# A change to a kernel

A Trainium2 kernel in Tile for eight cores. Each change is traced through the code before it is run; then its result is given, and at the end why.

## The inputs

From the reference program:

~~~python
D_MODEL = 1024
BATCH = 1
SEQ = 128
DEPTH = 1
DEC_BATCH = 1
DEC_SEQ = 1024
PAST_LEN = 128
GRID_W = 64
EPS = 1e-6
D_SSD = 2 * D_MODEL
SSD_HEADDIM = 64
SSD_HEADS = D_SSD // SSD_HEADDIM
SSD_STATE = 128
SSD_GROUPS = 4
SSD_CONV = 3
SSD_CHUNK = 128
BC_W = SSD_GROUPS * SSD_STATE
CONV_CH = D_SSD + 2 * BC_W
D_SGU = D_MODEL
SGU_CHUNK = 128
SGU_GROUP_DIM = 128
SGU_GROUPS = D_SGU // SGU_GROUP_DIM
D_FF = 2816
FFN_CONV = 3
SPLIT_Z = D_SSD
SPLIT_XBC = SPLIT_Z + CONV_CH
SPLIT_DT = SPLIT_XBC + 2 * SSD_HEADS
SPLIT_U = SPLIT_DT + D_SGU
SPLIT_V = SPLIT_U + D_SGU
SPLIT_GA = SPLIT_V + D_MODEL
IN_COLS = SPLIT_GA + D_MODEL
kernel_name = "hybrid_ssd_sgu_convffn_flow_step"
_first_inputs = setup_float32
_narrow_inputs = setup_float32
~~~

The reference program's inputs, by name, type and shape, before any split over the cores:

~~~text
x_prompt: bfloat16 [1, 128, 1024]
x_sample: bfloat16 [1, 1024, 1024]
state_ssd_fwd: bfloat16 [1, 1, 32, 64, 128]
state_ssd_bwd: bfloat16 [1, 1, 32, 64, 128]
c: bfloat16 [1, 1024]
c_ctx: bfloat16 [1024]
w_mod: bfloat16 [1, 1024, 6144]
b_mod: bfloat16 [1, 6144]
norm_mix_pre: bfloat16 [1, 1024]
norm_mix_post: bfloat16 [1, 1024]
norm_ffn_pre: bfloat16 [1, 1024]
norm_ffn_post: bfloat16 [1, 1024]
w_in: bfloat16 [1, 1024, 9280]
ssd_conv_w: bfloat16 [1, 3, 3072]
ssd_conv_b: bfloat16 [1, 3072]
ssd_a_log: bfloat16 [1, 2, 32]
ssd_dt_bias: bfloat16 [1, 2, 32]
ssd_d: bfloat16 [1, 32]
ssd_norm: bfloat16 [1, 2048]
sgu_norm_w: bfloat16 [1, 1024]
sgu_norm_b: bfloat16 [1, 1024]
sgu_w: bfloat16 [1, 8, 128, 128]
sgu_b: bfloat16 [1, 8, 128]
w_branch_ssd: bfloat16 [1, 2048, 1024]
w_branch_sgu: bfloat16 [1, 1024, 1024]
w_out: bfloat16 [1, 1024, 1024]
ffn_w_up: bfloat16 [1, 1024, 5632]
ffn_conv_w: bfloat16 [1, 3, 3, 5632]
ffn_conv_b: bfloat16 [1, 5632]
ffn_w_down: bfloat16 [1, 2816, 1024]
~~~

## The kernel

This version passes the check below. Parts that the changes do not touch are left out, as marked.

~~~python
import ml_dtypes
import numpy as np
import concourse.bass as bass
from concourse import mybir
F32 = mybir.dt.float32
BF = mybir.dt.bfloat16
AF = mybir.ActivationFunctionType
ALU = mybir.AluOpType
GROUPS = [list(range(8))]
ALL8 = ("core_a", "core_b", "hbm")
EPS = 1e-6
NSLOT = 3
def input_shard_spec():
    return {
        "x_prompt": (None, ALL8, None),
        "x_sample": (None, ALL8, None),
        "state_ssd_fwd": (None, None, ALL8, None, None),
        "state_ssd_bwd": (None, None, ALL8, None, None),
        "w_mod": (None, None, ALL8),
        "b_mod": (None, ALL8),
        "ssd_a_log": (None, None, ALL8),
        "ssd_dt_bias": (None, None, ALL8),
        "ssd_d": (None, ALL8),
    }
def _consts():
    k = np.arange(128)[:, None]
    i = np.arange(128)[None, :]
    ident = (k == i)
    tf = (k <= i)
    tb = (k >= i)
# ... lines 31 to 44 stand in the diff
        tc.tile_pool(name="wk", bufs=2) as wk,
        tc.tile_pool(name="wp", bufs=NSLOT) as wp,
        tc.tile_pool(name="psp", bufs=8, space=bass.MemoryType.PSUM) as psp,
    ):
        def P32(name):
            return psp.tile([128, 512], F32, name=name, tag="ps")
        def P16(name):
# ... lines 52 to 129 stand in the diff
        sy.dma_start(out=sgwp[:], in_=ins["sgu_w"][0, :, bass.ds(pid * 16, 16), :].rearrange("g i j -> i g j"))
        sgb = C([1, 8, 144], BF, "sgb")
        sy.dma_start(out=sgb[0:1, :, 0:128], in_=ins["sgu_b"][0:1, :, :])
        sy.dma_start(out=sgb[0:1, :, 128:144], in_=ins["sgu_b"][0:1, :, bass.ds(pid * 16, 16)])
        lnw = C([128, 1024], BF, "lnw", tag="o1")
        lnb = C([128, 1024], BF, "lnb", tag="o2")
        sy.dma_start(out=lnw[:], in_=ins["sgu_norm_w"][0, :].partition_broadcast(128))
        sy.dma_start(out=lnb[:], in_=ins["sgu_norm_b"][0, :].partition_broadcast(128))
# ... lines 138 to 146 stand in the diff
            return w
        w_in2 = w_in[0, :, :]
        wV = [whalf(w_in2, 8, V0 + 512 * i, "wV%d" % i) for i in range(2)]
# ... lines 150 to 174 stand in the diff
            xpv = xps[:, 0:576].rearrange("p (k c) -> p k c", k=4)
            for kk in range(4):
                k = 4 * hf + kk
# ... lines 178 to 199 stand in the diff
                incs = [cc.remote_dma_broadcast_einops(d, a, remote_sem=cc.sems[i], repeat="R p f -> S p R f") for i, (d, a) in enumerate(zip(dst, src))]
                for i, d in enumerate(dst):
                    cc.wait_inc(cc.sems[i], incs[i], acquire=[d])
        def alltoall(dst, src):
            with tc.collective(replica_groups=GROUPS, shared_outs=[dst], sems=1) as cc:
                inc = cc.remote_dma_broadcast_einops(dst, src, remote_sem=cc.sems[0], rearrange="R p S f -> S p R f")
                cc.wait_inc(cc.sems[0], inc, acquire=[dst])
        allgather([mall[:]], [mown[:].rearrange("p j c -> p (j c)")])
# ... lines 208 to 222 stand in the diff
            ks = slice(4 * hf, 4 * hf + 4)
            for c, cs, n in ((1, slice(0, 128), 128), (0, slice(128, 144), 16)):
                v.tensor_tensor(xn[:, ks, cs], xn[:, ks, cs], bc(g1[:, c, ks], n), ALU.mult)
                v.tensor_tensor(hown[:, ks, cs], xn[:, ks, cs], bc(modv(0, c)[:, ks], n), ALU.add)
        allgather([h[:].rearrange("p r k c -> p r (k c)") for h in hall],
                  [hown[:, 4 * i:4 * i + 4, :].rearrange("p k c -> p (k c)") for i in range(2)])
        def expand(m, name, gv=None):
            o = C([128, 8, 144], BF, name)
            for c, cs, n in ((1, slice(0, 128), 128), (0, slice(128, 144), 16)):
                src = gv[:, c, :] if gv is not None else modv(m, c)
                g.tensor_copy(o[:, :, cs], bc(src, n))
            return o
        hp = C([128, 8, 128], BF, "hp")
        for i in range(2):
            v.tensor_copy(hp[:, 4 * i:4 * i + 4, :].rearrange("p k (r c) -> p k r c", c=16), hall[i][:, :, :, 128:144].rearrange("p r k c -> p k r c"))
        def hcols(hset, k, q):
            hx = hset[k // 4]
            if q < 2:
                return hx[:, 4 * q:4 * q + 4, k % 4, 0:128]
            return hx[:, :, k % 4, 128:144]
# ... lines 243 to 245 left out
        QN = (512, 512, 128)
        def pview(ap, q):
            return ap[:, 0:QN[q]].rearrange("p (a b) -> p a b", b=(128 if q < 2 else 16))
        rps = P32("rps")
        t.matmul(rps[:, 0:16], lhsT=ones[0:1, :], rhs=srow[:], start=True, stop=True)
# ... lines 251 to 253 left out
        s.activation(Aneg[:], brow[:, 8:16], AF.Exp)
        v.tensor_scalar(Aneg[:], Aneg[:], -1.0, None, ALU.mult)
        dps = P32("dps")
        for c in range(9):
            for k in range(8):
                t.matmul(dps[:, 8 * c:8 * c + 8], lhsT=hchunk(hall, k, c), rhs=wssd[:, k, 768:776], start=(k == 0), stop=(k == 7))
        dtr = C([128, 2, 9, 4], F32, "dtr")
        for d in range(2):
            v.tensor_tensor(dtr[:, d], dps[:, 0:72].rearrange("p (c d h) -> p d c h", c=9, d=2)[:, d], bc(brow[:, 4 * d:4 * d + 4], 9, 1), ALU.add)
        dab = C([128, 72], F32, "dab")
        dtf = dtr[:].rearrange("p d c h -> p (d c h)")
        v.scalar_tensor_tensor(dab[:], dtf, -1.0, dtf, ALU.mult, ALU.max)
        s.activation(dab[:], dab[:], AF.Exp, scale=-1.0)
        s.activation(dab[:], dab[:], AF.Ln, bias=1.0)
        dt = C([128, 2, 9, 4], F32, "dt")
        v.scalar_tensor_tensor(dt[:].rearrange("p d c h -> p (d c h)"), dtf, 0.0, dab[:], ALU.max, ALU.add)
        a = C([128, 2, 9, 4], F32, "a")
        for d in range(2):
            v.tensor_tensor(a[:, d], dt[:, d], bc(Aneg[:, 4 * d:4 * d + 4], 9, 1), ALU.mult)
        aps = P32("aps")
        a2 = a[:].rearrange("p d c h -> p d (c h)")
        t.matmul(aps[:, 0:36], lhsT=Tf32, rhs=a2[:, 0, :], start=True, stop=True)
        t.matmul(aps[:, 36:72], lhsT=Tb32, rhs=a2[:, 1, :], start=True, stop=True)
        t.matmul(aps[:, 72:144], lhsT=ones32, rhs=a[:].rearrange("p d c h -> p (d c h)"), start=True, stop=True)
        acs = C([128, 72], F32, "acs")
        v.tensor_copy(acs[:], aps[:, 0:72])
        wdec = C([128, 2, 9, 4], F32, "wdec")
        wdf = wdec[:].rearrange("p d c h -> p (d c h)")
        v.tensor_tensor(wdf, aps[:, 72:144], acs[:], ALU.subtract)
        s.activation(wdf, wdf, AF.Exp)
# ... lines 284 to 300 stand in the diff
        def evac(o, i):
            ev[0] += 1
            if ev[0] % 2:
# ... lines 304 to 333 stand in the diff
                t.transpose(tp[:, 128 * j:128 * j + 128], xbc[:, j, cs], ident)
            evac(xB[:, c, :], tp[:, 0:384])
            xw = wk.tile([128, 2, 4, 64], BF, name="xw")
            x4 = xB[:, c, 0:256].rearrange("p (h e) -> p h e", h=4)
            v.tensor_tensor(xw[:], bc(x4, 2, 1), bc(wdec[:, :, c, :], 64, 3), ALU.mult)
            sp = P32("sp")
            if c < 8:
                t.matmul(sp[:], lhsT=xB[:, c, 256:384], rhs=xw[:].rearrange("p d h e -> p (d h e)"), start=True, stop=True)
                s.copy(Sall[:, c].rearrange("p d e -> p (d e)"), sp[:])
            else:
                for d in range(2):
                    for tl in range(2):
# ... lines 346 to 365 stand in the diff
            cs = slice(128 * c, 128 * c + 128)
            R = wk.tile([128, 2, 4, 128], BF, name="R")
            for d, T, eng in ((0, Tf, v), (1, Tb, g)):
                eng.tensor_tensor(R[:, d], bc(T, 4, 1), bc(a[:, d, c, :], 128, 2), ALU.mult)
            cbp = P32("cbp")
            t.matmul(cbp[:, 0:128], lhsT=xbc[:, 2, cs], rhs=xbc[:, 3, cs], start=True, stop=True)
            CB = wk.tile([128, 2, 128], BF, name="CB")
            v.tensor_tensor(CB[:], bc(cbp[:, 0:128], 2, 1), TfTb.rearrange("p (d i) -> p d i", d=2), ALU.mult)
            Dp = P32("Dp")
            Rf = R[:].rearrange("p d h i -> p d (h i)")
# ... lines 376 to 382 stand in the diff
            x4 = xB[:, c, 0:256].rearrange("p (h e) -> p h e", h=4)
            g.tensor_tensor(xd[:], bc(x4, 2, 1), bc(dt[:, :, c, :], 64, 3), ALU.mult)
            if c < 8:
                CE = wk.tile([128, 2, 4, 128], BF, name="CE")
# ... lines 387 to 393 stand in the diff
            nmm = 4 if c < 8 else 2
            for tl in range(2):
                for i in range(nmm):
                    for hh in range(2):
                        h = 2 * tl + hh
                        o = ypv[64 * hh:64 * hh + 64, tl, :]
                        d = i % 2
                        if i < 2:
                            l, r = xd[:, d, h, :], M[:, d, h, :]
                        else:
                            l, r = H[:, c, d, 64 * h:64 * h + 64], CE[:, d, h, :]
                        t.matmul(o, lhsT=l, rhs=r, start=(i == 0), stop=(i == nmm - 1))
            y1 = wk.tile([128, 2, 128], BF, name="y1")
            for tl in range(2):
                v.scalar_tensor_tensor(y1[:, tl, :], xbc[:, tl, cs], Dcol[:, tl:tl + 1], ypv[:, tl, :], ALU.mult, ALU.add)
            if c < 8:
                v.tensor_tensor(ysend[:, c, :, 0:128], y1[:], zs[:, :, cs], ALU.mult)
            else:
                v.tensor_tensor(ysend[:, :, :, 128:144].rearrange("p s t i -> p t s i"), y1[:].rearrange("p t (s i) -> p t s i", s=8),
                                zs[:, :, cs].rearrange("p t (s i) -> p t s i", s=8), ALU.mult)
        alltoall(yall.rearrange("p r t i -> p r (t i)"), ysend.rearrange("p r t i -> p r (t i)"))
        hst2 = C([128, 2, 8, 256], BF, "hst2", tag="A1")
        hstall = [hst2[:, d] for d in range(2)]
        allgather(hstall, [hst[:, d].rearrange("p t n -> p (t n)") for d in range(2)])
        for d in range(2):
# ... lines 419 to 427 stand in the diff
        gw2e = expand(5, "gw2e", gw2)
        sgT = C([128, 8, 144], BF, "sgT")
        for hf in range(2):
            tp = P16("sgp")
            tv = tp[:, 0:576].rearrange("p (k c) -> p k c", k=4)
            for kk in range(4):
                gg = 4 * hf + kk
                t.transpose(tv[:, kk, 0:128], sgw[:, gg, :], ident)
                t.transpose(tv[:, kk, 128:144], sgwp[:, gg, :], ident[0:16, 0:16])
            v.tensor_copy(sgT[:, 4 * hf:4 * hf + 4, :], tv)
        def ln_v(lhs, name):
            vps = [P32("vps%d" % i) for i in range(2)]
            st6 = C([128, 2, 6], F32, name + "st")
# ... lines 441 to 447 left out
            v.tensor_scalar(rv[:], mv[:, 1:2], EPS, None, ALU.add)
            g.tensor_tensor(rv[:], rv[:], half[:, 0:1], ALU.pow)
            vn = C([128, 1024], BF, name, tag=name)
            for i in range(2):
                v.tensor_scalar(vn[:, 512 * i:512 * i + 512], vps[i][:], mv[:, 0:1], rv[:], ALU.subtract, ALU.mult)
            v.tensor_tensor(vn[:], vn[:], lnw[:], ALU.mult)
            v.tensor_tensor(vn[:], vn[:], lnb[:], ALU.add)
# ... lines 455 to 457 left out
        def tok_proj(w, fn):
            for j0 in range(0, 8, 3):
                n = min(3, 8 - j0)
                ps = P32("tk")
                pv = ps[:, 0:144 * n].rearrange("p (j c) -> p j c", c=144)
                for j in range(n):
                    for k in range(8):
                        t.matmul(pv[:, j, :], lhsT=w[(j0 + j) // 4][:, k, 128 * ((j0 + j) % 4):128 * ((j0 + j) % 4) + 128], rhs=hown[:, k, :], start=(k == 0), stop=(k == 7))
                fn(j0, n, pv)
        uT = C([128, 8, 144], BF, "uT", tag="t1")
        tok_proj(wU, lambda j0, n, pv: v.tensor_copy(uT[:, j0:j0 + n, :], pv))
        ysg = C([128, 8, 144], BF, "ysg", tag="t3")
        for j0 in range(0, 8, 3):
            n = min(3, 8 - j0)
            ps = P32("sps")
            pv = ps[:, 0:144 * n].rearrange("p (j c) -> p j c", c=144)
            for j in range(n):
                gg = j0 + j
                t.matmul(pv[:, j, :], lhsT=ones[0:1, :], rhs=sgb[0:1, gg, :], start=True, stop=False)
                t.matmul(pv[:, j, 0:128], lhsT=vns[:, 128 * gg:128 * gg + 128], rhs=sgT[:, gg, 0:128], start=False, stop=False)
                t.matmul(pv[:, j, 128:144], lhsT=vnp[:, 128 * gg:128 * gg + 128], rhs=sgT[:, gg, 128:144], start=False, stop=True)
# ... lines 479 to 492 stand in the diff
            ps = P32("bgp")
            pv = ps[:, 0:144 * n].rearrange("p (j c) -> p j c", c=144)
# ... lines 495 to 509 stand in the diff
            ps = P32("bsp")
            pv = ps[:, 0:144 * n].rearrange("p (j c) -> p j c", c=144)
            for j in range(n):
                for k in range(16):
                    t.matmul(pv[:, j, :], lhsT=wSS[(j0 + j) // 2][:, k, 128 * ((j0 + j) % 2):128 * ((j0 + j) % 2) + 128], rhs=yw[:, k, :], start=(k == 0), stop=(k == 15))
            v.tensor_tensor(m1[:, j0:j0 + n, :], pv, ga[:, j0:j0 + n, :], ALU.mult)
            v.tensor_tensor(m1[:, j0:j0 + n, :], m1[:, j0:j0 + n, :], m2[:, j0:j0 + n, :], ALU.add)
        mix = C([128, 8, 144], BF, "mix", tag="t1")
        sq1 = C([128, 8, 144], BF, "sq1", tag="sq")
        for j0 in range(0, 8, 3):
            n = min(3, 8 - j0)
            ps = P32("mxp")
            pv = ps[:, 0:144 * n].rearrange("p (j c) -> p j c", c=144)
            for j in range(n):
                for k in range(8):
# ... lines 525 to 544 stand in the diff
        for q in range(3):
            n = 128 if q < 2 else 96
            for r0 in range(0, 8, 4):
                w = wslot("wd%d%d" % (q, r0))[:].rearrange("p (r n) -> p r n", r=4)
                for r1 in range(0, 4, 2):
# ... lines 550 to 565 stand in the diff
        for q in (2,):
            g.memset(gs[q][96:128, :, :], 0.0)
        def grid(u_):
            return u_[:, 0:1188].rearrange("p (r c) -> p r c", c=66)
        for tl in range(3):
            n = 128 if tl < 2 else 96
# ... lines 572 to 578 stand in the diff
                    for k in range(8):
                        t.matmul(pview(ps[0:n, :], q), lhsT=wup[:, k, c0:c0 + n], rhs=hcols(h2all, k, q), start=(k == 0), stop=(k == 7))
                    if q < 2:
# ... lines 582 to 597 stand in the diff
                        s.activation(gel[0:n, cs], ps[0:n, 0:QN[q]], AF.Gelu_apprx_tanh, bias=bcol)
                    else:
                        o = gs[tl][0:n, 4 * q:4 * q + 4, 0:128] if q < 2 else gs[tl][0:n, :, 128:144]
                        v.scalar_tensor_tensor(o, pview(ps[0:n, :], q), bcol, pview(gel[0:n, OFF[q]:OFF[q] + 512], q) if q < 2 else gel[0:n, 1024:1152].rearrange("p (a b) -> p a b", b=16), ALU.add, ALU.mult)
            alltoall(gall[tl], gs[tl][:])
        fps = [P32("fps%d" % i) for i in range(3)]
        for q in range(3):
# ... lines 605 to 607 left out
                    o = fps[j // 3][:, 144 * (j % 3):144 * (j % 3) + 144]
                    t.matmul(o, lhsT=wd[2 * q + r // 4][0:n, r % 4, 128 * j:128 * j + 128], rhs=gall[q][0:n, r, :],
                             start=(q == 0 and r == 0 and j % 3 == 0), stop=(q == 2 and r == 7), skip_group_check=True)
        sq3 = C([128, 8, 144], BF, "sq3", tag="sq")
        ff = C([128, 8, 144], BF, "ff", tag="t3")
        for b in range(3):
            n = min(3, 8 - 3 * b)
# ... lines 615 to 622 stand in the diff
        for k in range(8):
            t.transpose(op[:, 128 * k:128 * k + 128], ff[:, k, 0:128], ident)
            t.transpose(op2[0:16, 128 * k:128 * k + 128], ff[:, k, 128:144], ident)
        of = C([128, 1024], BF, "of", tag="o1")
        ofp = C([16, 1024], BF, "ofp", tag="o2")
        v.tensor_copy(of[:], op[:])
        s.copy(ofp[:], op2[0:16, :])
        oall = [C([128, 8, 512], BF, "oall%d" % i, tag="hall%d" % i) for i in range(2)]
        oallp = C([16, 8, 1024], BF, "oallp", tag="SH")
        allgather([oall[0][:], oall[1][:], oallp[:]], [of[:, 0:512], of[:, 512:1024], ofp[:]])
        for i in range(2):
            sy.dma_start(out=outs[1][0, :, 512 * i:512 * i + 512].rearrange("(r p) f -> p r f", p=128), in_=oall[i][:])
        nc.scalar.dma_start(out=outs[0][0, :, :].rearrange("(r p) f -> p r f", p=16), in_=oallp[:])
~~~

## The check

Each version is built for the chip and then run in the instruction-level simulator with its race detector on. The run must end, and the outputs must be finite and agree with the reference within bounds. A version can fail by a data race, a semaphore race, a deadlock, NaN or inf, wrong values, a read of memory that it has not written, or a refusal by the build. The simulator fills memory that was never written with NaN and refuses most reads of bytes that still belong to an earlier tile. Tile gives a tile its slot at its first write; tiles of one tag take their slots in the order in which the code first writes them, while other ready work may be reordered; a deadlock over slots is found when the kernel is built.

## Change 1, to the kernel above

~~~diff
--- before.py
+++ after.py
@@ -31,14 +31,16 @@
     uf = (k > i)
     ub = (k < i)
     ones = np.ones((128, 128))
-    return np.concatenate([ident, tf, tb, uf, ub, ones], axis=1)
+    sel = [(k == 32 * c + i % 32) & (i < 96) for c in range(4)]
+    mask = (k % 32 == i[:, 0:32])
+    return np.concatenate([ident, tf, tb, uf, ub, ones, *sel, mask], axis=1)
 def kernel(tc, ins, outs):
     nc = tc.nc
     v, s, g, t, sy = nc.vector, nc.scalar, nc.gpsimd, nc.tensor, nc.sync
     cst = _consts()
     cb_d = nc.inline_tensor(cst.astype(ml_dtypes.bfloat16), name="cst_bf")
-    cf_d = nc.inline_tensor(cst[:, [*range(128, 384), *range(640, 768)]].astype(np.float32), name="cst_f32")
-    pid = sy.partition_id()
+    cf_d = nc.inline_tensor(cst[:, [*range(128, 384), *range(640, 768), *range(0, 128)]].astype(np.float32), name="cst_f32")
+    pid = nc.partition_id()
     grp = pid // 2
     with (
         tc.tile_pool(name="cp", bufs=1) as cp,
@@ -52,78 +54,82 @@
             return psp.tile([128, 1024], BF, name=name, tag="ps")
         def C(shape, dt, name, **kw):
             return cp.tile(shape, dt, name=name, **kw)
-        cb = C([128, 768], BF, "cb")
+        cb = C([128, 1312], BF, "cb")
         sy.dma_start(out=cb[:], in_=cb_d[:, :])
         ident, Tf, Tb, Uf, Ub, ones = (cb[:, 128 * i:128 * (i + 1)] for i in range(6))
         TfTb = cb[:, 128:384]
+        sel = [cb[:, 768 + 128 * c:768 + 128 * c + 96] for c in range(4)]
+        msk = cb[0:96, 1280:1312]
+        prowA = C([32, 128], BF, "prowA")
+        prow = C([64, 128], BF, "prow")
+        prow2 = C([64, 128], BF, "prow2")
+        v.memset(prowA[:], 0.0)
+        v.memset(prow[:], 0.0)
+        v.memset(prow2[:], 0.0)
+        def rows(dst, r0, src, eng=sy):
+            n = src.shape[0]
+            eng.dma_start(out=dst[r0:r0 + n, 0:src.shape[1]], in_=src)
+        def vec(name, w=128):
+            ap = ins[name]
+            ap = ap[0, :] if len(ap.shape) == 2 else ap[:]
+            return ap.rearrange("(k p) -> k p", p=w)
+        rows(prowA, 0, vec("c_ctx"))
+        rows(prowA, 8, vec("c"))
+        rows(prowA, 16, vec("norm_mix_pre"))
+        rows(prowA, 24, vec("b_mod"))
         xs_in = C([128, 1024], BF, "xs_in", tag="o1")
         xp_in = C([16, 1024], BF, "xp_in", tag="o2")
         sy.dma_start(out=xs_in[:], in_=ins["x_sample"][0, :, :])
         sy.dma_start(out=xp_in[:], in_=ins["x_prompt"][0, :, :])
-        prow = C([128, 128], BF, "prow")
-        prow2 = C([128, 128], BF, "prow2")
-        g.memset(prow[:], 0.0)
-        g.memset(prow2[:], 0.0)
-        def rows(dst, r0, src):
-            n = src.shape[0]
-            sy.dma_start(out=dst[r0:r0 + n, 0:src.shape[1]], in_=src)
-        def vec(name, w=128):
-            ap = ins[name]
-            ap = ap[0, :] if len(ap.shape) == 2 else ap[:]
-            return ap.rearrange("(k p) -> k p", p=w)
-        rows(prow, 0, vec("c_ctx"))
-        rows(prow, 8, vec("c"))
-        rows(prow, 16, vec("norm_mix_pre"))
-        rows(prow, 48, vec("b_mod"))
-        wmod = C([128, 8, 768], BF, "wmod", tag="A1")
+        wmod = C([128, 8, 768], BF, "wmod", tag="SH")
         for kk in range(0, 8, 2):
             sy.dma_start(out=wmod[:, kk:kk + 2, :], in_=ins["w_mod"][0, 128 * kk:128 * (kk + 2), :].rearrange("(k p) n -> p k n", p=128))
-        rows(prow, 24, vec("norm_mix_post"))
-        rows(prow, 32, vec("norm_ffn_pre"))
-        rows(prow, 40, vec("norm_ffn_post"))
-        rows(prow, 54, vec("ssd_norm"))
-        cwt, cbt = ins["ssd_conv_w"], ins["ssd_conv_b"]
-        for tap in range(3):
-            rows(prow, 70 + 2 * tap, cwt[0, tap, bass.ds(pid * 256, 256)].rearrange("(k p) -> k p", p=128))
-        rows(prow, 76, cwt[0, :, bass.ds(grp * 128 + 2048, 128)])
-        rows(prow, 79, cwt[0, :, bass.ds(grp * 128 + 2560, 128)])
-        rows(prow, 82, cbt[0, bass.ds(pid * 256, 256)].rearrange("(k p) -> k p", p=128))
-        rows(prow, 84, cbt[0:1, bass.ds(grp * 128 + 2048, 128)])
-        rows(prow, 85, cbt[0:1, bass.ds(grp * 128 + 2560, 128)])
         srow = C([1, 16], BF, "srow")
-        sy.dma_start(out=srow[0:1, 0:8], in_=ins["ssd_dt_bias"][0:1, :, :].rearrange("o d h -> o (d h)"))
-        sy.dma_start(out=srow[0:1, 8:16], in_=ins["ssd_a_log"][0:1, :, :].rearrange("o d h -> o (d h)"))
-        cf = C([128, 384], F32, "cf")
-        sy.dma_start(out=cf[:], in_=cf_d[:, :])
-        Tf32, Tb32, ones32 = cf[:, 0:128], cf[:, 128:256], cf[:, 256:384]
+        s.dma_start(out=srow[0:1, 0:8], in_=ins["ssd_dt_bias"][0:1, :, :].rearrange("o d h -> o (d h)"))
+        s.dma_start(out=srow[0:1, 8:16], in_=ins["ssd_a_log"][0:1, :, :].rearrange("o d h -> o (d h)"))
+        cf = C([128, 512], F32, "cf")
         w_in = ins["w_in"]
         wssd = C([128, 8, 776], BF, "wssd", tag="wssd")
         def win(c0, n):
             return w_in[0, :, bass.ds(c0, n) if not isinstance(c0, int) else slice(c0, c0 + n)].rearrange("(k p) n -> p k n", p=128)
         sy.dma_start(out=wssd[:, :, 768:772], in_=win(pid * 4 + 5120, 4))
         sy.dma_start(out=wssd[:, :, 772:776], in_=win(pid * 4 + 5152, 4))
+        sy.dma_start(out=wssd[:, :, 256:512], in_=win(pid * 256 + 2048, 256))
         sy.dma_start(out=wssd[:, :, 512:640], in_=win(grp * 128 + 4096, 128))
         sy.dma_start(out=wssd[:, :, 640:768], in_=win(grp * 128 + 4608, 128))
-        sy.dma_start(out=wssd[:, :, 256:512], in_=win(pid * 256 + 2048, 256))
         sy.dma_start(out=wssd[:, :, 0:256], in_=win(pid * 256, 256))
-        h0 = C([128, 4, 128], BF, "h0")
-        sy.dma_start(out=h0[:, 0:2, :], in_=ins["state_ssd_fwd"][0, 0, :, :, :].rearrange("(t a) p n -> (a p) t n", a=2))
-        sy.dma_start(out=h0[:, 2:4, :], in_=ins["state_ssd_bwd"][0, 0, :, :, :].rearrange("(t a) p n -> (a p) t n", a=2))
+        sy.dma_start(out=cf[:], in_=cf_d[:, :])
+        Tf32, Tb32, ones32, id32 = (cf[:, 128 * i:128 * i + 128] for i in range(4))
+        cwt, cbt = ins["ssd_conv_w"], ins["ssd_conv_b"]
+        for tap in range(3):
+            rows(prow, 40 + 2 * tap, cwt[0, tap, bass.ds(pid * 256, 256)].rearrange("(k p) -> k p", p=128), s)
+        rows(prow, 46, cwt[0, :, bass.ds(grp * 128 + 2048, 128)], s)
+        rows(prow, 49, cwt[0, :, bass.ds(grp * 128 + 2560, 128)], s)
+        rows(prow, 52, cbt[0, bass.ds(pid * 256, 256)].rearrange("(k p) -> k p", p=128), s)
+        rows(prow, 54, cbt[0:1, bass.ds(grp * 128 + 2048, 128)], s)
+        rows(prow, 55, cbt[0:1, bass.ds(grp * 128 + 2560, 128)], s)
+        rows(prow, 0, vec("norm_mix_post"), s)
+        rows(prow, 8, vec("norm_ffn_pre"), s)
+        rows(prow, 16, vec("norm_ffn_post"), s)
+        rows(prow, 24, vec("ssd_norm"), s)
         Dcol = C([128, 2], BF, "Dcol")
         for a in range(2):
             for tt in range(2):
                 hh = 2 * tt + a
-                sy.dma_start(out=Dcol[64 * a:64 * a + 64, tt:tt + 1], in_=ins["ssd_d"][0, hh:hh + 1].partition_broadcast(64))
+                s.dma_start(out=Dcol[64 * a:64 * a + 64, tt:tt + 1], in_=ins["ssd_d"][0, hh:hh + 1].partition_broadcast(64))
+        h0 = C([128, 4, 128], BF, "h0")
+        sy.dma_start(out=h0[:, 0:2, :], in_=ins["state_ssd_fwd"][0, 0, :, :, :].rearrange("(t a) p n -> (a p) t n", a=2))
+        sy.dma_start(out=h0[:, 2:4, :], in_=ins["state_ssd_bwd"][0, 0, :, :, :].rearrange("(t a) p n -> (a p) t n", a=2))
         fcw = ins["ffn_conv_w"]
         for hf in range(2):
             base = 2816 * hf
             w9 = fcw[0, :, :, bass.ds(pid * 352 + base, 352)].rearrange("a b c -> (a b) c")
             for q in range(2):
-                rows(prow2, 27 * hf + 9 * q, w9[:, 128 * q:128 * q + 128])
-            rows(prow2, 27 * hf + 18, w9[:, 256:352])
+                rows(prow2, 27 * hf + 9 * q, w9[:, 128 * q:128 * q + 128], g)
+            rows(prow2, 27 * hf + 18, w9[:, 256:352], g)
             b1 = ins["ffn_conv_b"][0:1, bass.ds(pid * 352 + base, 352)]
-            rows(prow2, 54 + 3 * hf, b1[:, 0:256].rearrange("o (k p) -> (o k) p", p=128))
-            rows(prow2, 54 + 3 * hf + 2, b1[:, 256:352])
+            rows(prow2, 54 + 3 * hf, b1[:, 0:256].rearrange("o (k p) -> (o k) p", p=128), g)
+            rows(prow2, 54 + 3 * hf + 2, b1[:, 256:352], g)
         sgw = C([128, 8, 128], BF, "sgw", tag="vns")
         sy.dma_start(out=sgw[:], in_=ins["sgu_w"][0, :, :, :].rearrange("g i j -> i g j"))
         sgwp = C([16, 8, 128], BF, "sgwp", tag="vnp")
@@ -138,9 +144,10 @@
         U0, V0, GA0, GB0 = 5184, 6208, 7232, 8256
         def wslot(name):
             return wp.tile([128, 4096], BF, name=name, tag="w")
-        def whalf(src, K, c0, name):
+        def whalf(src, K, c0, name, tag=None):
             n = 4096 // K
-            w = wslot(name)[:].rearrange("p (k n) -> p k n", k=K)
+            w = wslot(name) if tag is None else C([128, 4096], BF, name, tag=tag)
+            w = w[:].rearrange("p (k n) -> p k n", k=K)
             st = K // 2
             for kk in range(0, K, st):
                 sy.dma_start(out=w[:, kk:kk + st, :], in_=src[128 * kk:128 * (kk + st), c0:c0 + n].rearrange("(k p) n -> p k n", p=128))
@@ -150,25 +157,32 @@
         wU = [whalf(w_in2, 8, U0 + 512 * i, "wU%d" % i) for i in range(2)]
         wGA = [whalf(w_in2, 8, GA0 + 512 * i, "wGA%d" % i) for i in range(2)]
         wGB = [whalf(w_in2, 8, GB0 + 512 * i, "wGB%d" % i) for i in range(2)]
-        wSG = [whalf(ins["w_branch_sgu"][0, :, :], 8, 512 * i, "wSG%d" % i) for i in range(2)]
+        wSG = [whalf(ins["w_branch_sgu"][0, :, :], 8, 512 * i, "wSG%d" % i, "wssd" if i == 0 else None) for i in range(2)]
         wSS = [whalf(ins["w_branch_ssd"][0, :, :], 16, 256 * i, "wSS%d" % i) for i in range(4)]
-        wWO = [whalf(ins["w_out"][0, :, :], 8, 512 * i, "wWO%d" % i) for i in range(2)]
-        half = C([128, 144], F32, "half")
+        half = C([128, 2], F32, "half")
         v.memset(half[:], -0.5)
-        def rsqrt_mean(ps_ap, n, name, cols=144):
-            var = C([128, cols], F32, name + "_v", tag="var%d" % cols)
-            v.tensor_scalar(var[:], ps_ap, 1.0 / n, EPS, ALU.mult, ALU.add)
-            r = C([128, cols], F32, name)
-            g.tensor_tensor(r[:], var[:], half[:, 0:cols], ALU.pow)
-            return r
+        def rsqrt_mean(sq, nk, n, name, sc=1.0):
+            ps = P32("sumps")
+            for cols, cnt, o in ((slice(0, 128), 128, 0), (slice(128, 144), 16, 1)):
+                for k in range(nk):
+                    t.matmul(ps[0:cnt, o:o + 1], lhsT=sq[:, k, cols], rhs=ones[:, 0:1], start=(k == 0), stop=(k == nk - 1))
+            r = C([128, 2], F32, name)
+            v.memset(r[:], 1.0)
+            for cnt, o in ((128, 0), (16, 1)):
+                v.tensor_scalar(r[0:cnt, o:o + 1], ps[0:cnt, o:o + 1], sc / n, EPS, ALU.mult, ALU.add)
+            g.tensor_tensor(r[:], r[:], half[:], ALU.pow)
+            rb = P32("rbps")
+            t.matmul(rb[:, 0:128], lhsT=r[:, 0:1].to_broadcast([128, 128]), rhs=id32, start=True, stop=True)
+            t.matmul(rb[:, 128:144], lhsT=r[0:16, 1:2].to_broadcast([16, 128]), rhs=id32[0:16, 0:16], start=True, stop=True)
+            return rb[:, 0:144]
         def bc(ap, n, pos=2):
             return ap.unsqueeze(pos).to_broadcast([*ap.shape[:pos], n, *ap.shape[pos:]])
         pps = P16("pps")
-        t.transpose(pps[:, 0:128], prow[:], ident)
-        pc = C([128, 128], F32, "pc")
-        v.tensor_copy(pc[:], pps[:, 0:128])
+        t.transpose(pps[:, 0:32], prowA[:], ident[0:32, 0:32])
+        pcA = C([128, 32], F32, "pcA")
+        v.tensor_copy(pcA[:], pps[:, 0:32])
         csil = C([128, 2, 8], BF, "csil")
-        s.activation(csil[:], pc[:, 0:16].rearrange("p (c k) -> p c k", c=2), AF.Silu)
+        s.activation(csil[:], pcA[:, 0:16].rearrange("p (c k) -> p c k", c=2), AF.Silu)
         xT = C([128, 8, 144], BF, "xT")
         for hf in range(2):
             xps = P16("xps")
@@ -178,22 +192,17 @@
                 t.transpose(xpv[:, kk, 0:128], xs_in[:, 128 * k:128 * k + 128], ident)
                 t.transpose(xpv[:, kk, 128:144], xp_in[:, 128 * k:128 * k + 128], ident[0:16, 0:16])
             s.copy(xT[:, 4 * hf:4 * hf + 4, :], xpv)
-        def ones_sum(sq, n):
-            ps = P32("sumps")
-            for k in range(n):
-                t.matmul(ps[:, 0:144], lhsT=ones, rhs=sq[:, k, :], start=(k == 0), stop=(k == n - 1))
-            return ps[:, 0:144]
         sq0 = C([128, 8, 144], BF, "sq0", tag="sq")
         v.tensor_tensor(sq0[:], xT[:], xT[:], ALU.mult)
-        rs0 = rsqrt_mean(ones_sum(sq0, 8), 1024, "rs0")
+        rs0 = rsqrt_mean(sq0, 8, 1024, "rs0")
         xn = C([128, 8, 144], BF, "xn", tag="t1")
-        v.tensor_tensor(xn[:], xT[:], bc(rs0[:], 8, 1), ALU.mult)
+        v.tensor_tensor(xn[:], xT[:], bc(rs0, 8, 1), ALU.mult)
         mps = P32("mps")
         for j in range(6):
             for k in range(8):
                 t.matmul(mps[:, 2 * j:2 * j + 2], lhsT=wmod[:, k, 128 * j:128 * j + 128], rhs=csil[:, :, k], start=(k == 0), stop=(k == 7))
         mown = C([128, 6, 2], F32, "mown")
-        v.tensor_tensor(mown[:], mps[:, 0:12].rearrange("p (j c) -> p j c", c=2), bc(pc[:, 48:54], 2), ALU.add)
+        v.tensor_tensor(mown[:], mps[:, 0:12].rearrange("p (j c) -> p j c", c=2), bc(pcA[:, 24:30], 2), ALU.add)
         mall = C([128, 8, 12], F32, "mall")
         def allgather(dst, src):
             with tc.collective(replica_groups=GROUPS, shared_outs=[d for d in dst], sems=len(dst)) as cc:
@@ -208,15 +217,15 @@
         mt = mall[:].rearrange("p r (j c) -> p (r j) c", c=2)
         def modv(m, c):
             return mt[:, 8 * m:8 * m + 8, c]
-        def gain(m, wcol, plus1, name):
+        def gain(m, wc, plus1, name, sc=1.0):
             o = C([128, 2, 8], F32, name)
             for c in range(2):
                 if plus1:
-                    v.scalar_tensor_tensor(o[:, c, :], modv(m, c), 1.0, pc[:, wcol:wcol + 8], ALU.add, ALU.mult)
+                    v.scalar_tensor_tensor(o[:, c, :], modv(m, c), 1.0, wc, ALU.add, ALU.mult)
                 else:
-                    v.tensor_tensor(o[:, c, :], modv(m, c), pc[:, wcol:wcol + 8], ALU.mult)
+                    v.scalar_tensor_tensor(o[:, c, :], modv(m, c), sc, wc, ALU.mult, ALU.mult)
             return o
-        g1 = gain(1, 16, True, "g1")
+        g1 = gain(1, pcA[:, 16:24], True, "g1")
         hown = C([128, 8, 144], BF, "hown")
         hall = [C([128, 8, 4, 144], BF, "hall%d" % i, tag="hall%d" % i) for i in range(2)]
         for hf in range(2):
@@ -284,17 +293,21 @@
         v.tensor_tensor(wdf, wdf, dt[:].rearrange("p d c h -> p (d c h)"), ALU.mult)
         cdec = C([128, 2, 9, 4], F32, "cdec")
         s.activation(cdec[:].rearrange("p d c h -> p (d c h)"), aps[:, 72:144], AF.Exp)
+        ppsB = P16("ppsB")
+        t.transpose(ppsB[:, 0:64], prow[:], ident[0:64, 0:64])
+        pc = C([128, 64], F32, "pc")
+        v.tensor_copy(pc[:], ppsB[:, 0:64])
         dg1 = C([128, 4, 3, 128], BF, "dg1")
         for tl in range(4):
             for tap in range(3):
-                col = 70 + 2 * tap + tl if tl < 2 else 76 + 3 * (tl - 2) + tap
+                col = 40 + 2 * tap + tl if tl < 2 else 46 + 3 * (tl - 2) + tap
                 v.tensor_scalar(dg1[:, tl, tap, :], ident, pc[:, col:col + 1], None, ALU.mult)
         pre = C([128, 4, 1156], BF, "pre", tag="pre")
         for c0 in (0, 1025, 1155):
             n = 2 if c0 == 1025 else 1
             v.memset(pre[:, :, c0:c0 + n], 0.0)
         xbc = C([128, 4, 1152], BF, "xbc", tag="xbc")
-        zs = C([128, 2, 1152], BF, "zs")
+        zs = C([128, 2, 1152], BF, "zs", tag="zs")
         PRE0 = (1, 513, 1027)
         OFF = (0, 512, 1024)
         ev = [0]
@@ -304,30 +317,37 @@
                 v.tensor_copy(o, i)
             else:
                 s.copy(o, i)
-        for tl, c0 in ((0, 256), (1, 384), (2, 512), (3, 640)):
-            for q in range(3):
-                ps = P32("pj")
-                for k in range(8):
-                    t.matmul(pview(ps, q), lhsT=wssd[:, k, c0:c0 + 128], rhs=hcols(hall, k, q), start=(k == 0), stop=(k == 7))
-                evac(pre[:, tl, PRE0[q]:PRE0[q] + QN[q]], ps[:, 0:QN[q]])
-            for q in range(3):
-                ps = P32("cv")
-                for tap in range(3):
-                    o = PRE0[q] - 1 + tap
-                    t.matmul(ps[:, 0:QN[q]], lhsT=dg1[:, tl, tap, :], rhs=pre[:, tl, o:o + QN[q]], start=(tap == 0), stop=(tap == 2))
-                col = 82 + tl
-                s.activation(xbc[:, tl, OFF[q]:OFF[q] + QN[q]], ps[:, 0:QN[q]], AF.Silu, bias=pc[:, col:col + 1])
-        for tl in range(2):
-            for q in range(3):
-                ps = P32("pz")
-                for k in range(8):
-                    t.matmul(pview(ps, q), lhsT=wssd[:, k, 128 * tl:128 * tl + 128], rhs=hcols(hall, k, q), start=(k == 0), stop=(k == 7))
-                s.activation(zs[:, tl, OFF[q]:OFF[q] + QN[q]], ps[:, 0:QN[q]], AF.Silu)
         xB = C([128, 9, 384], BF, "xB", tag="xB")
         SH = C([128, 2, 8, 2, 256], BF, "SH", tag="SH")
         Sall, H = SH[:, 0], SH[:, 1]
         hst = C([128, 2, 2, 128], BF, "hst")
-        for c in [8, *range(8)]:
+        hps = P16("hps")
+        for j in range(4):
+            t.transpose(hps[:, 128 * j:128 * j + 128], h0[:, j, :], ident)
+        hcur = C([128, 2, 256], F32, "hcur")
+        v.tensor_copy(hcur[:].rearrange("p d e -> p (d e)"), hps[:, 0:512])
+        last_silu = [None]
+        def recur(d, c, last=False):
+            v.tensor_copy(H[:, c, d, :], hcur[:, d, :])
+            if last:
+                return
+            h4 = hcur[:, d, :].rearrange("p (h e) -> p h e", h=4)
+            v.tensor_tensor(h4, h4, bc(cdec[:, d, c, :], 64, 2), ALU.mult)
+            v.tensor_tensor(hcur[:, d, :], hcur[:, d, :], Sall[:, c, d, :], ALU.add)
+        def proj(c0, q, fn):
+            ps = P32("pj")
+            for k in range(8):
+                t.matmul(pview(ps, q), lhsT=wssd[:, k, c0:c0 + 128], rhs=hcols(hall, k, q), start=(k == 0), stop=(k == 7))
+            fn(ps[:, 0:QN[q]])
+        def conv(tl, pieces, o):
+            ps = P32("cv")
+            c = 0
+            for p0, n in pieces:
+                for tap in range(3):
+                    t.matmul(ps[:, c:c + n], lhsT=dg1[:, tl, tap, :], rhs=pre[:, tl, p0 - 1 + tap:p0 - 1 + tap + n], start=(tap == 0), stop=(tap == 2))
+                c += n
+            last_silu[0] = s.activation(xbc[:, tl, o:o + c], ps[:, 0:c], AF.Silu, bias=pc[:, 52 + tl:53 + tl])
+        def state(c):
             tp = P16("tp")
             cs = slice(128 * c, 128 * c + 128)
             for j in range(3):
@@ -346,20 +366,35 @@
                         o = 128 * (2 * d + tl)
                         t.matmul(sp[:, o:o + 128], lhsT=xw[:, d, 2 * tl:2 * tl + 2, :].rearrange("p h e -> p (h e)"), rhs=xB[:, c, 256:384], start=True, stop=True)
                 v.tensor_copy(hst[:].rearrange("p d t n -> p (d t n)"), sp[:])
-        hps = P16("hps")
-        for j in range(4):
-            t.transpose(hps[:, 128 * j:128 * j + 128], h0[:, j, :], ident)
-        hcur = C([128, 2, 256], F32, "hcur")
-        v.tensor_copy(hcur[:].rearrange("p d e -> p (d e)"), hps[:, 0:512])
-        for st in range(8):
-            for d, eng in ((0, v), (1, g)):
-                c = st if d == 0 else 7 - st
-                eng.tensor_copy(H[:, c, d, :], hcur[:, d, :])
-                if st == 7:
-                    continue
-                h4 = hcur[:, d, :].rearrange("p (h e) -> p h e", h=4)
-                eng.tensor_tensor(h4, h4, bc(cdec[:, d, c, :], 64, 2), ALU.mult)
-                eng.tensor_tensor(hcur[:, d, :], hcur[:, d, :], Sall[:, c, d, :], ALU.add)
+        XC = ((0, 256), (1, 384), (2, 512), (3, 640))
+        def silu_z(tl, q):
+            def f(ps):
+                last_silu[0] = s.activation(zs[:, tl, OFF[q]:OFF[q] + QN[q]], ps, AF.Silu)
+            proj(128 * tl, q, f)
+        for tl, c0 in XC:
+            proj(c0, 0, lambda ps: evac(pre[:, tl, 1:513], ps))
+            conv(tl, [(1, 384)], 0)
+        for c in range(3):
+            state(c)
+            recur(0, c)
+        for tl, c0 in XC:
+            proj(c0, 1, lambda ps: evac(pre[:, tl, 513:1025], ps))
+            proj(c0, 2, lambda ps: evac(pre[:, tl, 1027:1155], ps))
+            conv(tl, [(385, 512)], 384)
+            conv(tl, [(897, 128), (1027, 128)], 896)
+        for q in range(3):
+            for tl in range(2):
+                silu_z(tl, q)
+        for c in (7, 6, 5, 4, 3):
+            state(c)
+            recur(1, c)
+        for c in (2, 1, 0):
+            recur(1, c, c == 0)
+        for c in (3, 4, 5, 6, 7):
+            recur(0, c, c == 7)
+        state(8)
+        def after_silu(i):
+            tc.add_manual_dep(i.ins, last_silu[0].ins.name, mybir.DependencyInfo(mybir.DependencyClass.NoSync, mybir.DependencyReason.DATA), reason="act table")
         yy2 = C([128, 2, 8, 2, 144], BF, "yy2", tag="pre")
         ysend, yall = yy2[:, 0], yy2[:, 1]
         for c in [8, *range(8)]:
@@ -376,7 +411,7 @@
             t.matmul(Dp[:], lhsT=Uf, rhs=Rf[:, 0, :], start=True, stop=False)
             t.matmul(Dp[:], lhsT=Ub, rhs=Rf[:, 1, :], start=False, stop=True)
             L = wk.tile([128, 4, 128], BF, name="L")
-            s.activation(L[:].rearrange("p h i -> p (h i)"), Dp[:], AF.Exp)
+            after_silu(s.activation(L[:].rearrange("p h i -> p (h i)"), Dp[:], AF.Exp))
             M = wk.tile([128, 2, 4, 128], BF, name="M")
             v.tensor_tensor(M[:], bc(L[:], 2, 1), bc(CB[:], 4, 2), ALU.mult)
             xd = wk.tile([128, 2, 4, 64], BF, name="xd")
@@ -387,7 +422,7 @@
                 for d in range(2):
                     Ap = P32("Ap")
                     t.matmul(Ap[:], lhsT=ones, rhs=Rf[:, d, :], start=True, stop=True)
-                    s.activation(CE[:, d].rearrange("p h i -> p (h i)"), Ap[:], AF.Exp)
+                    after_silu(s.activation(CE[:, d].rearrange("p h i -> p (h i)"), Ap[:], AF.Exp))
                 v.tensor_tensor(CE[:].rearrange("p d h i -> p (d h) i"), CE[:].rearrange("p d h i -> p (d h) i"), bc(xbc[:, 3, cs], 8, 1), ALU.mult)
             yp = P32("yp")
             ypv = yp[:, 0:256].rearrange("p (t i) -> p t i", t=2)
@@ -419,9 +454,9 @@
             nc.scalar.dma_start(out=outs[2 + d][0, 0, :, :, :].rearrange("(q a) p n -> (a p) q n", a=2),
                                 in_=hstall[d].rearrange("p r (t n) -> p (r t) n", t=2))
         s1 = None
-        gw1 = gain(2, 24, False, "gw1")
-        g2 = gain(4, 32, True, "g2")
-        gw2 = gain(5, 40, False, "gw2")
+        gw1 = gain(2, pc[:, 0:8], False, "gw1", 0.5)
+        g2 = gain(4, pc[:, 8:16], True, "g2")
+        gw2 = gain(5, pc[:, 16:24], False, "gw2")
         gw1e = expand(2, "gw1e", gw1)
         g2e = expand(4, "g2e", g2)
         s2e = expand(3, "s2e")
@@ -479,14 +514,15 @@
             v.tensor_tensor(ysg[:, j0:j0 + n, :], pv, uT[:, j0:j0 + n, :], ALU.mult)
         ga = C([128, 8, 144], BF, "ga", tag="ga")
         gb = C([128, 8, 144], BF, "gb", tag="gb")
-        tok_proj(wGA, lambda j0, n, pv: s.activation(ga[:, j0:j0 + n, :], pv, AF.Sigmoid))
-        tok_proj(wGB, lambda j0, n, pv: s.activation(gb[:, j0:j0 + n, :], pv, AF.Sigmoid))
+        tok_proj(wGA, lambda j0, n, pv: s.activation(ga[:, j0:j0 + n, :], pv, AF.Tanh, scale=0.5))
+        tok_proj(wGB, lambda j0, n, pv: s.activation(gb[:, j0:j0 + n, :], pv, AF.Tanh, scale=0.5))
         wdv = ins["ffn_w_down"][0, :, :].rearrange("(r q) n -> q r n", q=352)
         wd = []
         wup = C([128, 8, 704], BF, "wup", tag="wssd")
         fup = ins["ffn_w_up"]
         for hf in range(2):
             sy.dma_start(out=wup[:, :, 352 * hf:352 * hf + 352], in_=fup[0, :, bass.ds(pid * 352 + 2816 * hf, 352)].rearrange("(k p) n -> p k n", p=128))
+        wWO = [whalf(ins["w_out"][0, :, :], 8, 512 * i, "wWO%d" % i, "hall%d" % i) for i in range(2)]
         m2 = C([128, 8, 144], BF, "m2", tag="t2")
         for j0 in range(0, 8, 3):
             n = min(3, 8 - j0)
@@ -495,15 +531,15 @@
             for j in range(n):
                 for k in range(8):
                     t.matmul(pv[:, j, :], lhsT=wSG[(j0 + j) // 4][:, k, 128 * ((j0 + j) % 4):128 * ((j0 + j) % 4) + 128], rhs=ysg[:, k, :], start=(k == 0), stop=(k == 7))
-            v.tensor_tensor(m2[:, j0:j0 + n, :], pv, gb[:, j0:j0 + n, :], ALU.mult)
+            v.scalar_tensor_tensor(m2[:, j0:j0 + n, :], gb[:, j0:j0 + n, :], 1.0, pv, ALU.add, ALU.mult)
         yv = yall.rearrange("p r t i -> p (r t) i")
         yq = C([128, 2, 16, 144], BF, "yq", tag="xbc")
         ysq, yw = yq[:, 0], yq[:, 1]
         g.tensor_tensor(ysq, yv, yv, ALU.mult)
         for k in range(16):
-            v.tensor_scalar(yw[:, k, :], yv[:, k, :], pc[:, 54 + k:55 + k], None, ALU.mult)
-        rsy = rsqrt_mean(ones_sum(ysq, 16), 2048, "rsy")
-        v.tensor_tensor(ga[:], ga[:], bc(rsy[:], 8, 1), ALU.mult)
+            v.tensor_scalar(yw[:, k, :], yv[:, k, :], pc[:, 24 + k:25 + k], None, ALU.mult)
+        rsy = rsqrt_mean(ysq, 16, 2048, "rsy")
+        v.scalar_tensor_tensor(ga[:], ga[:], 1.0, bc(rsy, 8, 1), ALU.add, ALU.mult)
         m1 = C([128, 8, 144], BF, "m1", tag="m1")
         for j0 in range(0, 8, 3):
             n = min(3, 8 - j0)
@@ -525,20 +561,20 @@
                     t.matmul(pv[:, j, :], lhsT=wWO[(j0 + j) // 4][:, k, 128 * ((j0 + j) % 4):128 * ((j0 + j) % 4) + 128], rhs=m1[:, k, :], start=(k == 0), stop=(k == 7))
             s.activation(sq1[:, j0:j0 + n, :], pv, AF.Square)
             v.tensor_tensor(mix[:, j0:j0 + n, :], pv, gw1e[:, j0:j0 + n, :], ALU.mult)
-        rs1 = rsqrt_mean(ones_sum(sq1, 8), 1024, "rs1")
+        rs1 = rsqrt_mean(sq1, 8, 1024, "rs1", 0.25)
         x1 = C([128, 8, 144], BF, "x1")
-        v.tensor_tensor(mix[:], mix[:], bc(rs1[:], 8, 1), ALU.mult)
+        v.tensor_tensor(mix[:], mix[:], bc(rs1, 8, 1), ALU.mult)
         v.tensor_tensor(x1[:], mix[:], xT[:], ALU.add)
         sq2 = C([128, 8, 144], BF, "sq2", tag="sq")
         v.tensor_tensor(sq2[:], x1[:], x1[:], ALU.mult)
         x1g = C([128, 8, 144], BF, "x1g", tag="t3")
         v.tensor_tensor(x1g[:], x1[:], g2e[:], ALU.mult)
-        rs2 = rsqrt_mean(ones_sum(sq2, 8), 1024, "rs2")
+        rs2 = rsqrt_mean(sq2, 8, 1024, "rs2")
         h2 = C([128, 8, 144], BF, "h2", tag="t2")
         h2all = [C([128, 8, 4, 144], BF, "h2all%d" % i, tag="hall%d" % i) for i in range(2)]
         for hf in range(2):
             ks = slice(4 * hf, 4 * hf + 4)
-            v.tensor_tensor(x1g[:, ks, :], x1g[:, ks, :], bc(rs2[:], 4, 1), ALU.mult)
+            v.tensor_tensor(x1g[:, ks, :], x1g[:, ks, :], bc(rs2, 4, 1), ALU.mult)
             v.tensor_tensor(h2[:, ks, :], x1g[:, ks, :], s2e[:, ks, :], ALU.add)
         allgather([h[:].rearrange("p r k c -> p r (k c)") for h in h2all],
                   [h2[:, 4 * i:4 * i + 4, :].rearrange("p k c -> p (k c)") for i in range(2)])
@@ -550,16 +586,23 @@
                     sy.dma_start(out=w[0:n, r1:r1 + 2, :], in_=wdv[128 * q:128 * q + n, r0 + r1:r0 + r1 + 2, :])
                 wd.append(w)
         pps2 = P16("pps2")
-        t.transpose(pps2[:, 0:128], prow2[:], ident)
+        t.transpose(pps2[:, 0:64], prow2[:], ident[0:64, 0:64])
         pc2 = C([128, 64], F32, "pc2")
+        pc2b = C([128, 64], BF, "pc2b")
         v.tensor_copy(pc2[:], pps2[:, 0:64])
-        dg2 = C([128, 6, 9, 128], BF, "dg2", tag="A1")
-        for tl in range(6):
-            for tap in range(9):
-                g.tensor_scalar(dg2[:, tl, tap, :], ident, pc2[:, 9 * tl + tap:9 * tl + tap + 1], None, ALU.mult)
-        upt = C([128, 6, 18 * 66 + 130], BF, "upt", tag="SH")
+        v.tensor_copy(pc2b[:], pps2[:, 0:64])
+        wst = P32("wst")
+        for c in range(4):
+            t.matmul(wst[0:96, 54 * c:54 * c + 54], lhsT=sel[c], rhs=pc2b[:, 0:54], start=True, stop=True)
+        wsv = wst[0:96, 0:216].rearrange("p (c i y x) -> p c i y x", c=4, i=6, y=3)
+        wsb = C([96, 6, 3, 4], BF, "wsb")
+        for dx in range(3):
+            ps_ = slice(32 * dx, 32 * dx + 32)
+            v.tensor_copy(wsb[ps_].rearrange("p i y c -> p c i y"), wsv[ps_, :, :, :, dx])
+        st2 = C([96, 72, 32], BF, "st2")
+        v.tensor_tensor(st2[:], bc(msk, 72, 1), bc(wsb[:].rearrange("p i y c -> p (i y c)"), 32), ALU.mult)
+        upt = C([128, 3, 18 * 66 + 130], BF, "upt", tag="xbc")
         g.memset(upt[:], 0.0)
-        ups = [upt[:, i] for i in range(6)]
         gs = [C([128, 8, 144], BF, "gs%d" % i, tag=("ga", "gb", "m1")[i]) for i in range(3)]
         gallt = C([128, 3, 8, 144], BF, "gallt", tag="xB")
         gall = [gallt[:, i] for i in range(3)]
@@ -572,7 +615,8 @@
             gel = wk.tile([128, 1152], BF, name="gel")
             for hf in range(2):
                 ti = 3 * hf + tl
-                u_ = ups[ti]
+                it = 2 * tl + hf
+                u_ = upt[:, it % 3]
                 c0 = 352 * hf + 128 * tl
                 for q in range(3):
                     ps = P32("upp")
@@ -582,16 +626,21 @@
                         evac(grid(u_)[0:n, 1 + 8 * q:9 + 8 * q, 1:65], ps[0:n, :].rearrange("p (r c) -> p r c", c=64))
                     else:
                         evac(u_[0:n, 1189:1317], ps[0:n, 0:128])
+                Z = C([96, 4, 1318], BF, "Z%d" % it, tag=("SH", "A1", "pre")[it % 3])
+                for dx in range(3):
+                    for c in range(n // 32):
+                        sy.dma_start(out=Z[32 * dx:32 * dx + 32, c, 0:1316], in_=u_[32 * c:32 * c + 32, dx:dx + 1316])
                 for q in range(3):
                     ps = P32("fcv")
-                    if q < 2:
-                        for i in range(9):
-                            dy, dx = i // 3, i % 3
-                            t.matmul(ps[0:n, :].rearrange("p (r c) -> p r c", c=64), lhsT=dg2[0:n, ti, i, 0:n],
-                                     rhs=grid(u_)[0:n, 8 * q + dy:8 * q + dy + 8, dx:dx + 64], start=(i == 0), stop=(i == 8))
-                    else:
-                        for i in range(3):
-                            t.matmul(ps[0:n, 0:128], lhsT=dg2[0:n, ti, 3 + i, 0:n], rhs=u_[0:n, 1188 + i:1316 + i], start=(i == 0), stop=(i == 2))
+                    for c in range(n // 32):
+                        zg = Z[:, c, 0:1188].rearrange("p (r c) -> p r c", c=66)
+                        o = ps[32 * c:32 * c + 32, :]
+                        if q < 2:
+                            for dy in range(3):
+                                t.matmul(o.rearrange("p (r c) -> p r c", c=64), lhsT=st2[:, 12 * ti + 4 * dy + c, :],
+                                         rhs=zg[:, 8 * q + dy:8 * q + dy + 8, 0:64], start=(dy == 0), stop=(dy == 2), tile_position=(0, 32 * c))
+                        else:
+                            t.matmul(o[:, 0:128], lhsT=st2[:, 12 * ti + 4 + c, :], rhs=Z[:, c, 1188:1316], start=True, stop=True, tile_position=(0, 32 * c))
                     bcol = pc2[0:n, 54 + ti:55 + ti]
                     cs = slice(OFF[q], OFF[q] + QN[q])
                     if hf == 0:
@@ -615,8 +664,8 @@
             pv = fps[b][:, 0:144 * n].rearrange("p (j c) -> p j c", c=144)
             s.activation(sq3[:, 3 * b:3 * b + n, :], pv, AF.Square)
             v.tensor_tensor(ff[:, 3 * b:3 * b + n, :], pv, gw2e[:, 3 * b:3 * b + n, :], ALU.mult)
-        rs3 = rsqrt_mean(ones_sum(sq3, 8), 1024, "rs3")
-        v.tensor_tensor(ff[:], ff[:], bc(rs3[:], 8, 1), ALU.mult)
+        rs3 = rsqrt_mean(sq3, 8, 1024, "rs3")
+        v.tensor_tensor(ff[:], ff[:], bc(rs3, 8, 1), ALU.mult)
         v.tensor_tensor(ff[:], ff[:], x1[:], ALU.add)
         op = P16("op")
         op2 = P16("op2")
~~~

### Trace

1. The diff, hunk by hunk.
   - Constants: `sel` (4×128 columns) and `mask` (32) are appended, `cf_d` gains an identity, and `pid` comes from `nc`.
   - Preamble: `prow` is split into `prowA` [32,128] and `prow` [64,128]. `wmod` moves to tag `SH`. Loads spread over the sync, scalar and gpsimd queues.
   - `whalf` takes a tag: `wSG0` goes to `wssd`, and later `wWO0/1` go to `hall0/1`.
   - `rsqrt_mean` sums into PSUM columns, applies the power on [128,2], and spreads the result by an fp32 matmul. It returns PSUM.
   - `gain` takes a column slice and a scale.
   - SSD: projection, conv, state and recurrence are interleaved, and manual edges after the last Silu are added.
   - Gates: Sigmoid becomes Tanh.
   - FFN conv: `dg2` becomes `wsb`/`st2`. `upt` has 3 slices in tag `xbc`. `Z` tiles sit in `SH`, `A1`, `pre`, with column-tiled matmuls.

2. Constants. The columns are 6·128 = 768, plus 4·128 = 512, plus 32, which is 1312, the width of `cb`. `sel[c]` starts at 768+128c and ends by 1248. `msk` is 1280:1312. The `cf` order is Tf, Tb, ones, ident, matching `Tf32, Tb32, ones32, id32`. Every slice lands on its matrix.

3. Parameter rows. `prowA`: 0–7, 8–15, 16–23, and `b_mod` at 24–29 (6144/8 = 768, six rows). Its readers are `pcA[:, 0:16]`, `16:24` and `24:30`.
   `prow`: norms at 0, 8, 16; `ssd_norm` at 24–39; taps at 40–45, 46–48, 49–51; biases at 52–55. Its readers are `40 + 2 * tap + tl`, `46 + 3 * (tl - 2) + tap`, `52 + tl`, `24 + k`, and `pc[:, 0:8]`, `8:16`, `16:24`. All agree. Unfilled rows are covered by the three memsets, so the transposes read no unwritten bytes.

4. `rsqrt_mean`. For `o=0`, `ps[0:128, 0:1]` sums 8 matmuls with `sq[:, k, 0:128]` stationary, giving token sums on partitions. For `o=1`, 16 tokens go to column 1. Does the second `start` spoil column 0? The Trainium skill's PSUM page says `first_mm` clears bits and not data, and column 0's group is already complete, so its sum stays.
   `v.memset(r[:], 1.0)` covers rows 16–127 of column 1, so the power sees finite input. GpSimd's operands `r` and `half` are both SBUF. The spread computes Σ_k r[k]·id[k,n] = r[n] for every row, so `rb[:, 0:144]` equals the old broadcast.
   Consumers are `xn`, `ga`, `mix`, `x1g` and `ff`, all on VectorE with one PSUM input each. `ln_v` reads only `half[:, 0:1]`, which still exists.

5. Slots by tag. `wssd`: 12416 B, then `wSG0` 8192, then `wup` 11264. `wup`'s first write stands before the `m2` matmuls that read `wSG0`. Can it block them? `wSG0` was loaded earlier, and those matmuls need `ysg` and `wSG1`, neither written by `wup`; it simply waits for release. `hall0/1`: hall 9216, `wWO` 8192, `h2all`, `oall`. `hall`'s printed readers precede `wWO`, and `wWO`'s readers precede `h2all`.

6. SP queue. `wd` has six tiles over three `w` slots, so the load of `wd[3]` waits for `wd[0]`, read only in the `fps` loop. That loop needs `gall`, then `gs`, then the new `sy.dma_start(out=Z[...` transfers, which stand later in the code on the same engine. Is this a cycle? The load of `wd[3]` has no free slot and is not ready, while the Z transfers use other tags and are ready. The Z transfers share no tag and no data with the `wd` loads, so they can be scheduled ahead. No tag dependency closes a ring: `Z0` needs `SH` free (last reader the chunk loop), `Z1` needs `hst2`'s output DMA, `Z2` needs `yy2` (last read into `yq`), and `Z3` to `Z5` need conv matmuls of `Z0` to `Z2`.

7. Space. Growth: `cb` 1088, `cf` 512, `st2` 4608, `wsb` 144, `pre` 10544−9248 = 1296, small tiles about 512. Savings: `A1` 13824−10544 = 3280, five `rs` tiles 2840, `var` 576, `half` 568, `pc` 256. The net is about 640 B before padding. The total cannot be formed from the printed lines.

8. Conv pieces. `(1, 384)` reads `pre` 0..385, all inside the first projection's 1..512 plus the zero at 0. `(385, 512)` reads 384..897. `(897, 128)` reads up to 1025, a zeroed halo. `(1027, 128)` reads 1026..1155, with both ends zeroed. Outputs are 0:384, 384:896 and 896:1152, so `xbc` is complete. The last call puts two finished groups side by side in one bank, which is harmless as in step 4.

9. Recurrence. Forward: c = 0,1,2 after their states, then 3..7. Backward: 7,6,5,4,3 after their states, then 2,1,0, whose states exist. Each `recur` stores `hcur` into `H` before the update, as before; the skipped updates are (1,0) and (0,7). All 16 `H` slices are written. `state(8)` fills `hst`. The manual edges run from later Exp instructions to an earlier Silu on the same engine, and no Silu depends on those Exp results, so there is no ring.

10. Gates. σ(x) = (1+tanh(x/2))/2. `m2` uses `gb+1` and `ga` becomes (ga+1)·rsy, so `m1` is doubled. `gw1` carries 0.5, and `rs1` scales the fourfold squares by 0.25. The factors cancel.

11. FFN weights. `wst[m, 54c+j]` = pc2b[32c + m%32, j], with j = 9·ti+3·dy+dx. `wsb[32dx+p, i, y, c]` therefore holds channel 32c+p, and `st2` index 12i+4y+c matches `12 * ti + 4 * dy + c`. The mask makes the three 32-row blocks add into output p.

12. Z. For dx=2 the source is 2:1318, exactly `upt`'s width. Grid reads use x+dx ≤ 65. The prompt reads 1188:1316 with dy=1, equal to the old taps 3..5. Bytes 1316–1317 of Z are unwritten and unread. it=0, it=3 and it=5 use slices 0, 0 and 2; reuse rewrites only interiors, leaving halos zero. With n=96, c runs 0..2.

13. Column tiles. `ps[32 * c:32 * c + 32, :]` has `tile_position=(0, 32 * c)`. The skill's TensorE page ties the column tile to the output's start partition, and operands start at partition 0, so the position matches. Each `start` clears only its own quadrant, and column tiles may share a bank.

14. Weighing. Every index, scale and halo closes. The riskiest new accesses are the Z transfers behind waiting `wd` loads on the sync engine; they close because Z's tags are separate and ready work may pass. Residual doubt covers the stride-0 fp32 stationary operand, `nc.partition_id()` and the space total. The forecast is a pass.

Verdict before the run: it passes the check (chance of passing: 80 in 100).

### Result

The version passed the check.

## Why change 1 passed

A near version deadlocked:

~~~text
concourse.bass_interp.DeadlockException: Deadlock detected!
Tile wU1_196 (needed by I-197, InstDMACopy from kernel.py::153) is waiting for a slot of tag 'w' of pool 'wp' (bufs=3); all of that tag's slots are held by wU0_193, wV0_187, wV1_190.
Tile wSG0_211 (needed by I-212, InstDMACopy from kernel.py::153) is waiting for a slot of tag 'wssd' of pool 'cp' (bufs=1); all of that tag's slots are held by wssd_138.
Tile hall0_354 (needed by I-364, InstRemoteDMABroadcastHostgenTriggerAnt from kernel.py::209) is waiting for a slot of tag 'hall0' (without tag= or offset=, a tile's tag is its name) of pool 'cp' (bufs=1); all of that tag's slots are held by wWO0_229.
[cut]
~~~

From that version to this one:

~~~diff
--- before.py
+++ after.py
@@ -160,5 +160,4 @@
         wSG = [whalf(ins["w_branch_sgu"][0, :, :], 8, 512 * i, "wSG%d" % i, "wssd" if i == 0 else None) for i in range(2)]
         wSS = [whalf(ins["w_branch_ssd"][0, :, :], 16, 256 * i, "wSS%d" % i) for i in range(4)]
-        wWO = [whalf(ins["w_out"][0, :, :], 8, 512 * i, "wWO%d" % i, "hall%d" % i) for i in range(2)]
         half = C([128, 2], F32, "half")
         v.memset(half[:], -0.5)
@@ -524,4 +523,5 @@
         for hf in range(2):
             sy.dma_start(out=wup[:, :, 352 * hf:352 * hf + 352], in_=fup[0, :, bass.ds(pid * 352 + 2816 * hf, 352)].rearrange("(k p) n -> p k n", p=128))
+        wWO = [whalf(ins["w_out"][0, :, :], 8, 512 * i, "wWO%d" % i, "hall%d" % i) for i in range(2)]
         m2 = C([128, 8, 144], BF, "m2", tag="t2")
         for j0 in range(0, 8, 3):
~~~

The change could most easily have broken at the reuse of `hall0` and `hall1`, pool `cp` with `bufs=1`. The deciding rule, from the check's description: Tile gives a tile its slot at its first write, and tiles of one tag are first written in code order.

In the near version the `wWO` line stood beside `wSS`, before the `allgather` that first writes `hall`. So `wWO0_229` took the slot, as the message says: `hall0_354` waits and the slot is held by `wWO0_229`. `wWO0` is freed only after the `mxp` matmuls, which read `m1`. `m1` needs `yw`, which comes from `yall`, `xbc` and the projections through `hcols(hall, k, q)`. That closes the ring. `wSG0_211` waiting for `wssd_138` follows: the readers of `wssd` multiply it with `hall`. The `wU1_196` line is likely a consequence too, through lines left out.

In this version `wWO = [whalf(ins["w_out"]...` stands after the `wup` loads. `hall` is then written first, read by its projections and released; `wWO0` and `wWO1` follow, and `h2all` comes after the `mxp` reads. Each tag's order agrees with the data flow. The build finds that deadlock, so the near version gives no program for a chip.

The trace in hindsight. Two details are wrong without touching the result: step 4 counts 8 matmuls per sum, which holds for `nk` = 8, but `rsy` sums 16; and what step 12 calls bytes 1316–1317 of `Z` are elements of each row. Step 5 decided it: "`hall`'s printed readers precede `wWO`, and `wWO`'s readers precede `h2all`" holds in its first half exactly the order the near version broke, though step 14 gave the riskiest place to the Z transfers. Step 7's sum holds: 8160 B of growth less 7520 B is 640 B, without the left-out lines. The `hall` reading in step 5 is limited to printed lines, since the `hchunk` and `ln_v` lines are left out. The pass settles for the build and simulator the open doubts on the stride-0 stationary operand, `nc.partition_id()`, the space and the Z transfers behind the waiting `wd` loads; it settles nothing about the chip.

To carry over. When a prefetched weight whose readers depend on an activation is moved into a one-slot tag shared with that activation, check that its first write stands after the activation's in the code, since otherwise it takes the slot first and its own release depends on that activation.
